# A change to a kernel

A Trainium2 kernel in raw Bass. Each change is traced through the code before it is run; then its result is given, and at the end why.

## The inputs

From the reference program:

~~~python
D_MODEL = 1024
BATCH = 1
SEQ = 512
DEPTH = 2
DA_HEADS = 4
DA_HEAD_DIM = 64
DA_V_DIM = 2 * DA_HEAD_DIM
DA_QK = 2 * DA_HEADS * DA_HEAD_DIM
DA_WIDTH = DA_HEADS * DA_V_DIM
DIL_GROUPS = ((128, 1), (512, 4), (2048, 16))
DB_HEADS = 8
DB_HEAD_DIM = 64
DB_WIDTH = DB_HEADS * DB_HEAD_DIM
N_BRANCH = 2
FFN_HIDDEN = -(-8 * D_MODEL // (3 * 256)) * 256
ROPE_THETA = 10000.0
Q_BLOCK = 128
NORM_EPS = 1e-6
SUBLN_EPS = 1e-5
NEG_INF = -1e30
IN_SIZES = [DA_QK, DA_QK, DA_WIDTH] + [DB_WIDTH] * (3 * len(DIL_GROUPS)) + [N_BRANCH * D_MODEL]
IN_COLS = sum(IN_SIZES)
CHUNK = 64
EPS = 1e-6
NEG_INF_2 = -1e30
N_MIXERS = 4
GROUP_W = D_MODEL // N_MIXERS
D_MIX = N_MIXERS * GROUP_W
HEAD_DIM = 64
POOL_WINDOWS = (2, 4, 8, 16)
N_POOL_GROUPS = len(POOL_WINDOWS)
POOL_GROUP = GROUP_W // N_POOL_GROUPS
CA_HEADS = GROUP_W // HEAD_DIM
CA_LEFT_CHUNKS = 8
CA_MAX_REL = 256
CA_REL_SIZE = CHUNK + CA_MAX_REL
SA_HEADS = GROUP_W // HEAD_DIM
IDX_HEADS = 8
IDX_DIM = 64
MLA_HEADS = 4
def setup_inputs(seed=0):
    out = dict(first_inputs(seed))
    for name, value in second_inputs(seed + 1).items():
        if name != "x":
            out[name + "_2"] = value
    return out
def setup_inputs(seed=0):
    import zlib
    import numpy as np
    out = dict(_drawn_inputs(seed))
    spreads = {}
    factors = {'t5_table_2': 6.379,
     'b_mod_2': 3.206,
     'g_mix_2': 5.669,
     'pool_scale_2': 5.902,
     'ca_rel_2': 6.601,
     'mla_g_cq_2': 8.0,
     'mla_g_ckv_2': 8.0,
     'mla_w_uq_2': 3.475,
     'g_group_2': 5.748,
     'g_ffn_2': 5.739}
    for name, (base, spread) in spreads.items():
        noise = np.random.default_rng([zlib.crc32(name.encode()), seed]).standard_normal(out[name].shape)
        drawn = base * np.exp(spread * noise) if base else spread * noise
        out[name] = jnp.asarray(drawn.astype(out[name].dtype))
    for name, factor in factors.items():
        out[name] = (out[name] * factor).astype(out[name].dtype)
    return out
~~~

## The kernel

This version passes the check below. Parts that the changes do not touch are left out, as marked.

~~~python
import math
from contextlib import ExitStack
import numpy as np
import concourse.bass as bass
from concourse import mybir
F32 = mybir.dt.float32
F32R = mybir.dt.float32r
ACT = mybir.ActivationFunctionType
ALU = mybir.AluOpType
AX = mybir.AxisListType.X
P = 128
DEPTH = 2
SEQ = 512
DM = 1024
KT = DM // P
# ... lines 16 to 40 left out
class Ring:
    def __init__(self, full, read):
        self.full, self.read, self.n = full, read, len(full)
    def slot(self, u):
        return u % self.n
    def turn(self, u, i, K):
        assert K % self.n == 0
        return u // self.n if i is None else i * (K // self.n) + u // self.n
    def is_full(self, u, i=None, K=0):
        return self.full[u % self.n], self.turn(u, i, K) + 1
    def is_free(self, u, i=None, K=0):
        return self.read[u % self.n], self.turn(u, i, K) + 1
# ... lines 53 to 57 left out
        return self.read[u % self.n]
BY_DVE = (2, 5, 7)
Z = 19
Z_ORDER = (2, 7, 6, 3, 4, 5, 11, 12, 13, 14, 15, 16, 0, 1, 8, 9, 10, 17, 18)
Z_FRONT = 12
# ... lines 63 to 69 stand in the diff
TURN_AT = {10: [("ca", 0)], 11: [("ca", 1), ("ca", 2)], 12: [("ca", 3)], 13: [("pool", 0)], 14: [("ml", 0)], 15: [("pool", 1)],
           16: [("ml", 1)], 17: [("pool", 2)], 18: [("ml", 2)], 19: [("pool", 3)], 20: [("ml", 3)], 22: [("sa", 0)], 24: [("sa", 1)],
           26: [("sa", 2)], 28: [("sa", 3)]}
OUT_AT = {21: [0], 22: [1], 23: [2], 24: [3], 25: [4], 26: [5], 27: [6], 28: [7]}
OUT_K = (0, 1, 2, 3, 6, 7)
REST_K = (4, 5)
ROPE_ROWS = (0, 2, 1, 3)
Y_TILE = {"pool": 0, "ca": 2, "sa": 4, "ml": 6}
# ... lines 78 to 84 stand in the diff
    return n // (TT - 1), 1 + n % (TT - 1)
class Uses:
    def __init__(self):
        self.at, self.n = {}, 0
    def add(self, *names):
# ... lines 90 to 94 left out
def mixing_uses():
# ... lines 96 to 102 left out
    for s in range(STEPS):
# ... lines 104 to 113 left out
        if s in TILE_AT:
            g.add(TILE_AT[s])
# ... lines 116 to 135 left out
class Chain:
    def __init__(self, eng, sem):
        self.eng, self.sem, self.n, self.loop = eng, sem, 0, None
    def __call__(self, ins):
# ... lines 140 to 142 left out
        if self.loop is not None:
# ... lines 144 to 147 left out
        self.loop, self.before = (i, K), self.n
# ... lines 149 to 152 left out
def shared(pool_sem, dve_sem, before=0):
# ... lines 154 to 159 left out
def counted(sem, before=0):
# ... lines 161 to 163 left out
def program(nc, t, out):
    ctx = ExitStack()
    with ctx:
        def sb(name, shape, where=ctx, dtype=F32):
            return where.enter_context(nc.sbuf_tensor(name, shape, dtype))
# ... lines 169 to 172 left out
        def sem(name):
            return ctx.enter_context(nc.semaphore(name))
# ... lines 175 to 191 left out
        o_high, o_rest, ob_rest, od_rest = (sem(n) for n in ("o_high", "o_rest", "ob_rest", "od_rest"))
# ... lines 193 to 224 left out
        G, S, T = Ring(G_full, G_read), Ring(S_full, S_read), Ring(T_full, T_read)
        O = Ring(O_full, O_read)
        psG = ctx.enter_context(nc.psum_tensor("psG", [P, 2, 512], F32))
        psS = ctx.enter_context(nc.psum_tensor("psS", [P, 2, 1024], F32))
# ... lines 229 to 231 left out
        ident, ones = sb("ident", [P, P]), sb("ones", [P, P])
# ... lines 233 to 264 left out
        def next_loads(sp, first, total=None, slots=range(RING)):
            for j in slots:
                if total is not None:
# ... lines 268 to 282 left out
        def load_chunk(sp, w, l, c, at=None):
            sp.dma_start(wring[:, c % RING, :, :], w[l, c if at is None else at]).then_inc(w_full[c % RING], 16)
        def next_chunks(sp, w, l, c, times, also=None):
            with sp.Fori(0, times) as i:
                for j in range(RING):
# ... lines 288 to 290 left out
                    if also is not None:
                        also(i, j)
        def cut_high(act, c, i=None, Kc=0):
            until(act, w_full[c % RING], 16 * (c // RING + 1) if i is None else i * (16 * Kc // RING) + 16 * (c // RING + 1))
# ... lines 295 to 306 left out
        def cut_rest(pool, c, i=None):
            until(pool, w_high, c + 1 if i is None else i * RING + (c + 1))
            pool.tensor_tensor(wLo[:, c % CUTS, :, :], wring[:, c % RING, :, :], wHi[:, c % CUTS, :, :], ALU.subtract).then_inc(w_cut[c % CUTS], 1)
        def cut_rests(pool, first, last):
            times = (last - first) // RING
# ... lines 312 to 315 left out
            for c in range(first + times * RING, last):
                cut_rest(pool, c)
        def gemm(pe, u, c, rhs, kts, i=None, Ku=0, Kc=0, start=True, stop=True, ready=None, used=True):
            pe.wait_ge(w_cut[c % CUTS], c // CUTS + 1 if i is None else i * (Kc // CUTS) + (c // CUTS + 1))
            if start:
                pe.wait_ge(*G.is_free(u, i, Ku))
            hi, lo = rhs
            for j, k in enumerate(kts):
                for n, (w, r) in enumerate(((wHi, hi), (wLo, hi), (wHi, lo))):
                    if ready is not None and n != 1:
                        pe.wait_ge(*ready(j)[n // 2])
                    mm = pe.matmul(psG[:, G.slot(u), :], w[:, c % CUTS, k, :], r(j),
# ... lines 328 to 346 left out
        def norm_pe(pe, tt, q0, n):
            pe.wait_ge(*T.is_free(tt))
            for j in range(n):
                pe.wait_ge(sq_full, q0 + j + 1)
                mm = pe.matmul(psT[:, T.slot(tt), :], ones[:, :], sq[:, (q0 + j) % 2, :], start=(j == 0), stop=(j == n - 1))
# ... lines 352 to 357 left out
        def norm_act_squares(act, st, tt, src, n, ready=None):
            for j in range(n):
                if ready is not None:
# ... lines 361 to 368 left out
                st.n += 1
            st.ends[st.n - 1] = tt
        def quarter_sums(pe, tt, parts, start=True, stop=True):
            for a in range(TT):
                for j, s in enumerate(parts):
# ... lines 374 to 389 stand in the diff
                mm = pe.matmul(psT[:, T.slot(tt), a * P:(a + 1) * P], spread[:, a, :], inv(tt), start=True, stop=True)
            mm.then_inc(rstd_full, 1)
        def norm_act_quarters(act, tt, width=DM):
            act.wait_ge(*T.is_full(tt))
# ... lines 394 to 397 left out
        def norm_dve_quarters(dve, tt, n, r, begun=False):
# ... lines 399 to 441 left out
        GK_DA, TK_DA, GK_DL = 6, 6, 14
        UK = 2 * DL
        TK_DL = 2 + 2 * UK
        g_Q0, g_DA = 0, 3
        d_GATE, d_VT, d_Q, d_K, d_OUT, d_V = range(GK_DA)
        g_DL = g_DA + (DA_HEADS - 1) * GK_DA + 3
# ... lines 448 to 455 left out
        t_N3, t_N4, t_X = t_N2 + 1, t_N2 + 2, t_N2 + 3
# ... lines 457 to 463 left out
        banks = [psT[:, 0, :], psT[:, 1, :], psG[:, 0, :], psG[:, 1, :]] + [psS[:, n // 2, 512 * (n % 2):512 * (n % 2) + 512] for n in range(4)]
        with nc.Block() as block:
            @block.sync
            def _(sp):
                sp.dma_start(ident[:, :], t["ident"]).then_inc(const_in, 16)
# ... lines 469 to 483 left out
            def _(dve):
# ... lines 485 to 495 left out
                for n in range(2):
                    dve.wait_ge(pro_row, n + 1)
                    dve.tensor_scalar(e_sb[0:HEADS, 0, 512 * n:512 * n + 512], psS[0:HEADS, 0, 512 * n:512 * n + 512], -1.0, None, ALU.mult).then_inc(pro_ev, 1)
                end = REL_AT + REL
                for n in range(DEPTH):
                    e = e_sb[0:HEADS, 1 + n, :]
                    dve.wait_ge(pro_row, n + 3)
                    did(dve.tensor_scalar(e[:, REL_AT:end], psS[0:HEADS, 1, 512 * n:512 * n + REL], -1.0, None, ALU.mult))
# ... lines 504 to 506 left out
            def _(act):
# ... lines 508 to 515 left out
            def _(pool):
                next_rest(pool, (0, 1))
            @block.tensor
            def _(pe):
# ... lines 520 to 523 left out
                for a in range(TT):
                    pe.wait_ge(xin[a], 16)
                    for k in range(KT):
                        mm = pe.transpose(banks[k][:, a * P:(a + 1) * P], xin_sb[:, a, k * P:(k + 1) * P], ident[:, :])
# ... lines 528 to 534 left out
                for n in range(2):
                    pe.matmul(psS[0:HEADS, 0, 512 * n:512 * n + 512], t5[0:32, :], t5_pick[0:32, 512 * n:512 * n + 512],
# ... lines 537 to 539 left out
                for n in range(DEPTH):
                    for j in range(3):
                        rows = min(P, REL - j * P)
                        at = REL - j * P - rows
                        mm = pe.matmul(psS[0:HEADS, 1, 512 * n + at:512 * n + at + rows], ca_rel[0:rows, n, j, :],
# ... lines 545 to 548 left out
        with nc.Fori(0, DEPTH) as l:
            with nc.Block() as block:
                @block.sync
                def _(sp):
# ... lines 553 to 568 left out
                    for n in range(2 * FT + 2, MODS):
                        for _ in range(2):
# ... lines 571 to 576 left out
                    next_chunks(sp, w, l, c, (CH1 - c) // RING)
                    next_loads(sp, l * CH1 + CH1, CH1)
                    next_landed(sp)
                @block.tensor
                def _(pe):
# ... lines 582 to 588 stand in the diff
                        def project(d, c):
                            gemm(pe, g_DA + d, CH1_DA + c, h, all_k, i, GK_DA, 4)
                        def scores(n):
                            if n < 2:
                                pe.wait_ge(*S.is_free(n, i, 4))
                            else:
                                pe.wait_ge(p_full, i * 4 + n - 1)
                            for c in range(2):
                                for k in (kHi, kLo):
                                    mm = pe.matmul(psS[:, S.slot(n), c * 512:(c + 1) * 512], qBoth[:, c, n * P:(n + 1) * P], k[:, c, :],
                                                   start=k is kHi, stop=k is kLo)
                            mm.then_inc(S.filled(n), 1)
                        def turn(n):
                            u = t_DA + n
                            pe.wait_ge(a_full, i * 4 + n + 1)
                            pe.wait_ge(*T.is_free(u, i, TK_DA))
                            for c in range(TT):
                                mm = pe.transpose(psT[:, T.slot(u), c * P:(c + 1) * P], Ad[:, n % 2, c * P:(c + 1) * P], ident[:, :])
# ... lines 607 to 611 left out
                        v = g_DA + d_VT
                        pe.wait_ge(vT_full, i + 1)
                        pe.wait_ge(*G.is_free(v, i, GK_DA))
                        for c in range(TT):
                            mm = pe.transpose(psG[:, G.slot(v), c * P:(c + 1) * P], vT[:, 0, c * P:(c + 1) * P], ident[:, :])
                        mm.then_inc(G.filled(v), 1)
                        scores(2)
                        turn(0)
# ... lines 620 to 626 stand in the diff
                        turn(3)
# ... lines 628 to 634 stand in the diff
                        mm.then_inc(G.filled(o), 1)
                        half = KT // 2
                        if not last:
                            gemm(pe, g_DA + d_V, CH1_DA + 6, h, range(half), i, GK_DA, 4, stop=False, used=False)
                        pe.wait_ge(osq_full, i + 1)
                        for b in range(2):
                            u = t_DA + 4 + b
                            pe.wait_ge(*T.is_free(u, i, TK_DA))
                            pe.matmul(psT[:, T.slot(u), 0:256], ones[:, :], sq[:, 1, 256 * b:256 * b + 256], start=True, stop=True)\
                              .then_inc(T.filled(u), 1)
                        if not last:
                            gemm(pe, g_DA + d_V, CH1_DA + 6, (tiles(hHi, half), tiles(hLo, half)), range(half, KT), i, GK_DA, 4, start=False)
# ... lines 647 to 649 left out
                    with pe.Fori(0, DL_PAIRS) as i:
                        def tile(j, c):
                            gemm(pe, g_DL + j, CH1_DL + c, h, all_k, i, GK_DL, 12)
                        def turn_v(n, ring, ps, u, K):
                            pe.wait_ge(vT_full, i * 3 + (DA_HEADS + n + 1))
                            pe.wait_ge(*ring.is_free(u, i, K))
                            for c in range(TT):
                                mm = pe.transpose(ps[:, ring.slot(u), c * P:(c + 1) * P], vT[:, (n + 1) % 2, c * P:(c + 1) * P], ident[:, :])
# ... lines 658 to 664 left out
                        turn_v(2, G, psG, g_DL + 10, GK_DL)
                        def scores(p):
                            heads = [(s_DL + 2 * p + n, 64 * n) for n in range(2)]
                            for u, b in heads:
                                pe.wait_ge(*S.is_free(u, i, UK))
                            for g in range(3):
                                k0, width = (0, SEQ) if g == 0 else (SEQ + P * (g - 1), P)
                                at = 0 if g == 0 else p * P
                                for u, b in heads:
                                    mm = pe.matmul(psS[:, S.slot(u), k0:k0 + width], qk[b:b + 64, 2 * g, p * P:(p + 1) * P],
# ... lines 675 to 677 left out
                        def turn(n):
                            u = t_DL + 2 + 2 * n
                            pe.wait_ge(a_full, i * UK + (4 * DA_HEADS + n + 1))
                            for part, chunks in ((0, range(4)), (1, range(4, 6))):
                                pe.wait_ge(*T.is_free(u + part, i, TK_DL))
                                for c in chunks:
                                    mm = pe.transpose(psT[:, T.slot(u + part), (c % 4) * P:(c % 4 + 1) * P],
                                                      Pm[:, n % 3, c * P:(c + 1) * P], ident[:, :])
                                mm.then_inc(T.filled(u + part), 1)
                        def values(p):
                            for part in (2, 3):
                                pe.wait_ge(*T.is_read(t_DL + 2 + 4 * p + part, i, TK_DL))
                            if p == 0:
                                pe.wait_ge(v_full, i * 3 + 3)
                                pe.wait_ge(*G.is_free(g_DL + 13, i, GK_DL))
                            for c in range(6):
                                for n in (2 * p, 2 * p + 1):
                                    b = 64 * (n % 2)
                                    v = Vt[:, 0, c, b:b + 64] if c < 4 else Vt[:, c - 3, p, b:b + 64]
                                    mm = pe.matmul(psG[b:b + 64, G.slot(g_DL + 13), p * P:(p + 1) * P], v,
# ... lines 698 to 712 left out
                    with pe.Fori(0, 2) as i:
                        for j in range(4):
                            gemm(pe, g_AB + 2 * j, CH1_AB + j, (tiles(oaHi), tiles(oaLo)), range(4), i, 8, 4, ready=None if j else both(counted(o_high), counted(o_rest)))
                            gemm(pe, g_AB + 2 * j + 1, CH1_AB + j, (tiles(obHi), tiles(obLo)), range(4, 8), i, 8, 4, ready=None if j else both(counted(o_high, DA_HEADS), counted(ob_rest)))
# ... lines 717 to 726 stand in the diff
                    with pe.Fori(0, 2) as i:
                        for j in range(4):
                            for part in range(3):
# ... lines 730 to 739 stand in the diff
                    credits(act, T)
                    act.sem_inc(w_high, CUTS)
                    norm_act_quarters(act, t_N1)
                    act.preload_act_table(ACT.Exp)
# ... lines 744 to 752 left out
                    def value_tile(u, i, nth, Ku=0):
                        act.wait_ge(*G.is_full(u, i, Ku))
                        act.activation(vT[:, 0, :], psG[:, G.slot(u), :], ACT.Copy).then_inc(vT_full, 1)
# ... lines 756 to 768 left out
                    for j in range(2):
                        act.wait_ge(*G.is_full(g_Q0 + j))
                        rope_turn(j, psG[:, G.slot(g_Q0 + j), :], j + 1)
# ... lines 772 to 776 left out
                    def attend(i, last):
                        def expo(n):
# ... lines 779 to 781 left out
                            for c in range(2):
                                ins = act.activation(Pd[:, n % 2, c, :], psS[:, S.slot(n), c * 512:(c + 1) * 512], ACT.Exp,
# ... lines 784 to 790 left out
                        def next_rope(j, d):
                            u = g_DA + d
                            act.wait_ge(*G.is_full(u, i, GK_DA))
                            rope_turn(j, psG[:, G.slot(u), :], i * 2 + j + 3)
                            follow(act, CH1_DA + 4 + j, u, i, 4, GK_DA)
# ... lines 796 to 798 left out
                        u = g_DA + d_GATE
                        act.wait_ge(*G.is_full(u, i, GK_DA))
                        act.activation(gates[:, i, :], psG[:, G.slot(u), :], ACT.Copy).then_inc(G.emptied(u), 1)
                        follow(act, CH1_DA + 3, u, i, 4, GK_DA)
                        u = g_DA + d_VT
                        act.wait_ge(*G.is_full(u, i, GK_DA))
                        act.activation(Vt[:, 0, :, :], psG[:, G.slot(u), :].rearrange("p (c d) -> p c d", c=TT), ACT.Copy).then_inc(G.emptied(u), 1)
# ... lines 806 to 808 left out
                        if not last:
                            next_rope(0, d_Q)
                        out_T(1)
                        out_T(2)
                        if not last:
                            cut_q(i * 2 + 3)
                        out_T(3)
                        if not last:
                            next_rope(1, d_K)
                        u = g_DA + (d_Q if last else d_OUT)
                        act.wait_ge(*G.is_full(u, i, GK_DA))
                        act.activation(sq[:, 1, :], psG[:, G.slot(u), :], ACT.Square).then_inc(osq_full, 1)
                        act.activation(oaT[:, i, :], psG[:, G.slot(u), :], ACT.Copy).then_inc(G.emptied(u), 1)
                        if not last:
# ... lines 823 to 829 left out
                        if not last:
                            u = g_DA + d_V
                            value_tile(u, i, i + 2, GK_DA)
                            follow(act, CH1_DA + 6, u, i, 4, GK_DA)
# ... lines 834 to 838 left out
                    with act.Fori(0, DL_PAIRS) as i:
# ... lines 840 to 843 left out
                        def values_T(j, n):
                            act.wait_ge(*G.is_full(g_DL + j, i, GK_DL))
                            o, s = vT[:, (n + 1) % 2, :], psG[:, G.slot(g_DL + j), :]
# ... lines 847 to 856 left out
                        def gate(j, n):
                            act.wait_ge(*G.is_full(g_DL + j, i, GK_DL))
                            act.activation(gates[:, i * 3 + (4 + n), :], psG[:, G.slot(g_DL + j), :], ACT.Copy).then_inc(G.emptied(g_DL + j), 1)
                        act.preload_act_table(ACT.Exp)
                        for j in range(6):
                            act.wait_ge(*G.is_full(g_DL + j, i, GK_DL))
                            follow(act, CH1_DL + j, g_DL + j, i, 12, GK_DL)
                            rope_turn(j % 2, psG[:, G.slot(g_DL + j), :], i * 6 + (2 * DA_HEADS + j + 1))
# ... lines 865 to 874 left out
                        values_out(2, G, psG, g_DL + 10, GK_DL)
# ... lines 876 to 897 left out
                        act.activation(obT[:, i, :].rearrange("p (t r) -> p r t", r=DL),
                                       psG[:, G.slot(g_DL + 13), :].rearrange("p (r t) -> p r t", r=DL), ACT.Copy).then_inc(G.emptied(g_DL + 13), 1)
# ... lines 900 to 914 left out
                    norm_act_squares(act, st, t_N3, lambda j: xT[:, j, :], KT, lambda j: act.wait_ge(*shared(x_full, xd_full)(j)))
                    norm_act_quarters(act, t_N3)
# ... lines 917 to 920 left out
                    with act.Fori(0, FT // 2) as i:
                        for j in range(2):
                            act.wait_ge(hid_full, i * 2 + j + 1)
                            act.wait_ge(*G.is_full(g_GU + 2 * j, i, 4))
                            act.activation(sl[:, j, :], psG[:, G.slot(g_GU + 2 * j), :], ACT.Silu).then_inc(G.emptied(g_GU + 2 * j), 1)
# ... lines 926 to 934 left out
                    norm_act_squares(act, st, t_X, tiles(xT), KT, lambda j: act.wait_ge(*shared(x_full, xd_full, 1)(j)))
                @block.gpsimd
                def _(pool):
# ... lines 938 to 955 left out
                def _(dve):
# ... lines 957 to 1014 left out
                    for j in range(2):
                        u = g_Q0 + j
                        dve.wait_ge(*G.is_full(u))
                        rope_add(j, psG[:, G.slot(u), :], G.is_read(u), j + 1, qk[:, j, :], False)
# ... lines 1019 to 1022 left out
                    def attend(i, last):
                        def largest(n):
                            until(dve, *S.is_full(n, i, 4))
                            did(dve.tensor_reduce(stat[:, n % 2, 0:2], psS[:, S.slot(n), :].rearrange("p (c k) -> p c k", c=2),
# ... lines 1027 to 1038 left out
                        def next_rope(j, d):
                            u = g_DA + d
                            until(dve, *G.is_full(u, i, GK_DA))
                            rope_add(j, psG[:, G.slot(u), :], G.is_read(u, i, GK_DA), i * 2 + j + 3, qk[:, j, :], False)
# ... lines 1043 to 1052 left out
                        if not last:
                            next_rope(0, d_Q)
# ... lines 1055 to 1069 left out
                    with dve.Fori(0, DL_PAIRS) as i:
                        did.enter(i, 8)
                        for j in range(6):
                            until(dve, *G.is_full(g_DL + j, i, GK_DL))
                            n = i * 6 + (2 * DA_HEADS + j + 1)
                            rope_add(j % 2, psG[:, G.slot(g_DL + j), :], G.is_read(g_DL + j, i, GK_DL), n, qk[:, j, :], j != 1)
                            until(dve, qk_full, n)
                            dve.sem_inc(rot_free, 1)
                        def largest(n):
# ... lines 1079 to 1081 left out
                            dve.tensor_tensor_reduce(Sm[:, s, :], psS[:, S.slot(u), 0:DL_KEYS], mask[:, n // 2, :], 1.0, -3.0e38,
# ... lines 1083 to 1098 left out
                    with dve.Fori(0, 2) as i:
                        did.enter(i, 8)
                        for j in range(4):
                            until(dve, sg_full, i * 4 + j + 1)
                            for b in range(2):
                                u = g_AB + 2 * j + b
                                until(dve, *G.is_full(u, i, 8))
                                dve.tensor_tensor(t2[:, b, :], psG[:, G.slot(u), :], sgs[:, j % 2, b, :], ALU.mult).then_inc(G.emptied(u), 1)
# ... lines 1107 to 1114 left out
                    def branch(g0, tt, r, gain, n, buf):
                        add_none(dve, did)
                        with dve.Fori(0, 2) as i:
                            did.enter(i, 4)
                            for j in range(4):
                                add_square(dve, did, j)
                                until(dve, *G.is_full(g0 + j, i, 4))
                                ps = psG[:, G.slot(g0 + j), :]
# ... lines 1123 to 1138 left out
                    normed(t_N3, 10, V1_FFNPRE, 1)
                    def modulate(j, i=None):
                        until(dve, mod_in[j % 2], 16 * (j // 2 + 1) if i is None else i * 32 + 16 * (j // 2 + 1))
# ... lines 1142 to 1145 left out
                    with dve.Fori(0, FT // 2) as i:
                        did.enter(i, 7)
                        for j in range(2):
# ... lines 1149 to 1151 left out
                            dve.tensor_tensor(sl[:, j, :], sl[:, j, :], psG[:, G.slot(u), :], ALU.mult).then_inc(G.emptied(u), 1)
# ... lines 1153 to 1209 left out
        t_N1, t_N2, t_X = tr["N1"], tr["N2"], tr["X"]
# ... lines 1211 to 1215 left out
        def psO(u):
            return psS[:, O.slot(u), 512:1024]
        with nc.Fori(0, DEPTH) as l:
            with nc.Block() as block:
                @block.sync
                def _(sp):
# ... lines 1222 to 1244 left out
                    next_loads(sp, l * CH2 + (DEPTH * CH1 + CH2), CH2)
                    next_landed(sp)
                @block.tensor
                def _(pe):
# ... lines 1249 to 1255 stand in the diff
                    def first_half(name):
                        gemm(pe, g[name], CH2_Z + z_pos[name], h, range(half), stop=False, used=False)
                    def second_half(name):
                        gemm(pe, g[name], CH2_Z + z_pos[name], (tiles(hHi, half), tiles(hLo, half)), range(half, KT), start=False)
                    def turn_values(name):
                        n, u = ("v6", "v15", "v16").index(name), tr[name]
                        pe.wait_ge(vT_full, n + 1)
                        pe.wait_ge(*T.is_free(u))
                        for c in range(TT):
                            mm = pe.transpose(psT[:, T.slot(u), c * P:(c + 1) * P], vT[:, n % 2, c * P:(c + 1) * P], ident[:, :])
                        mm.then_inc(T.filled(u), 1)
                    def index_scores(n):
# ... lines 1268 to 1273 left out
                        for b in range(2):
                            pe.wait_ge(*S.is_free(s_IDX + 2 * n + b))
                        for b in range(2):
                            u = s_IDX + 2 * n + b
                            pe.matmul(psS[:, S.slot(u), 0:nk], iq[64 * b:64 * b + 64, hp, qt * P:(qt + 1) * P],
                                      ik[64 * b:64 * b + 64, 0:nk], start=True, stop=True).then_inc(S.filled(u), 1)
                    for at, name in enumerate(Z_ORDER[:Z_FRONT]):
# ... lines 1281 to 1287 left out
                        if at == 3:
                            turn_values("v6")
                            pe.wait_ge(aux_in, 112)
                            for b in range(2):
                                pe.wait_ge(*S.is_free(s_KR + b))
                                pe.matmul(psS[:, S.slot(s_KR + b), 0:512], kr_pick[:, b, :], vT[:, 0, :], start=True, stop=True)\
                                  .then_inc(S.filled(s_KR + b), 1)
                    turn_values("v15")
                    def scores(p):
# ... lines 1297 to 1310 left out
                        for b in range(2):
                            pe.wait_ge(*S.is_free(s_ATT + 2 * p + b))
                        for b in range(2):
                            u = s_ATT + 2 * p + b
                            mm = pe.matmul(psS[:, S.slot(u), 0:nk], q[64 * b:64 * b + 64, :], k[64 * b:64 * b + 64, :],
# ... lines 1316 to 1318 left out
                        if kind == "ml":
                            for b in range(2):
                                u, r = s_ATT + 2 * p + b, 64 * b + 32 * hp
                                pe.matmul(psS[:, S.slot(u), 0:nk], qr[r:r + 32, cols], kr[r:r + 32, 0:nk], start=False, stop=True)\
                                  .then_inc(S.filled(u), 1)
                    def turn(p):
                        for n in (2 * p, 2 * p + 1):
                            pe.wait_ge(p_full, n + 1)
                            pe.wait_ge(*T.is_free(tr[n]))
                            for c in range(pair(p)[1] + 1):
                                mm = pe.transpose(psT[:, T.slot(tr[n]), c * P:(c + 1) * P], Pm[:, n % 4, c * P:(c + 1) * P], ident[:, :])
                            mm.then_inc(T.filled(tr[n]), 1)
                    def values(p):
# ... lines 1332 to 1342 left out
                        if hp == 0:
                            pe.wait_ge(*O.is_free(u))
# ... lines 1345 to 1351 left out
                    def small(name, parts, n=SEQ, at=0, first=True, last=True):
                        u = g[name]
                        if first:
                            pe.wait_ge(*G.is_free(u))
                        for j, (w, r) in enumerate(parts):
                            mm = pe.matmul(psG[:, G.slot(u), at:at + n], w, r, start=(j == 0), stop=(j == len(parts) - 1))
                        if last:
# ... lines 1359 to 1370 left out
                    def pool_mix(qt):
# ... lines 1372 to 1374 left out
                        pe.wait_ge(*O.is_free(u))
# ... lines 1376 to 1379 left out
                    def turn_mixed(name):
                        y, u = y_of(*name), g[name]
                        pe.wait_ge(y_full, done.index(name) + 1)
                        pe.wait_ge(*G.is_free(u))
                        for j in range(2):
                            mm = pe.transpose(psG[:, G.slot(u), j * P:(j + 1) * P], y[:, j * P:(j + 1) * P], ident[:, :])
# ... lines 1386 to 1388 left out
                    for s in range(STEPS):
# ... lines 1390 to 1395 left out
                        if s == 7:
                            first_half(TILE_AT[s])
                            for j, name in enumerate(("SQ", "SK")):
                                pe.wait_ge(inv_full, j + 2)
                                pe.wait_ge(*T.is_free(tr[name]))
# ... lines 1401 to 1404 left out
                            second_half(TILE_AT[s])
# ... lines 1406 to 1408 left out
                        if s in TILE_AT and s != 7:
                            tile(TILE_AT[s])
                        if s == 0:
                            turn_values("v16")
                        if s == 5:
                            norm_pe_quarters(pe, tr["CQ"], q_CQ, 2)
                        if s == 6:
                            norm_pe_quarters(pe, tr["CK"], q_CK, 1)
# ... lines 1417 to 1425 left out
                    def squares_of(j):
                        if j == 0:
                            pe.wait_ge(*T.is_free(t_N2))
# ... lines 1429 to 1431 left out
                    for qt in range(TT):
                        pe.wait_ge(*G.is_read(g["sa", qt]))
                    for j in range(KT):
                        at = 2 * (j % 4)
# ... lines 1436 to 1443 stand in the diff
                    with pe.Fori(0, 2) as i:
                        for j in range(4):
                            for part in range(3):
                                ks = range(8) if part < 2 else range(FT - 16)
# ... lines 1448 to 1453 stand in the diff
                    st = Squares()
                    credits(act, T)
                    def shifted(n0, col):
                        for j in range(KT):
# ... lines 1458 to 1463 left out
                    def copy(name, out, s=None, scale=1.0):
                        u = g[name]
                        act.wait_ge(*G.is_full(u))
                        act.activation(out, psG[:, G.slot(u), :] if s is None else s, ACT.Copy, scale=scale).then_inc(G.emptied(u), 1)
# ... lines 1468 to 1473 left out
                    def tile(name):
                        u = g[name]
                        if name in (6, 15, 16):
                            n = (6, 15, 16).index(name)
                            act.wait_ge(*G.is_full(u))
                            act.activation(vT[:, n % 2, :], psG[:, G.slot(u), :], ACT.Copy).then_inc(vT_full, 1)
                            act.wait_ge(vT_full, n + 1)
                            act.sem_inc(G.emptied(u), 1)
                        elif name == 7:
                            act.wait_ge(*G.is_full(u))
                            for b, out in ((0, ik), (64, sak)):
                                for at in (0, 64):
                                    ins = act.activation(out[at:at + 64, :], psG[b:b + 64, G.slot(u), :], ACT.Copy)
# ... lines 1487 to 1504 left out
                    def index_relu(n):
# ... lines 1506 to 1509 left out
                        act.activation(relu[:, n % 4, 0:nk], psS[:, S.slot(s_IDX + n), 0:nk], ACT.Relu).then_inc(S.emptied(s_IDX + n), 1)
                    for at, name in enumerate(Z_ORDER[:Z_FRONT]):
                        first, second = INDEX_AT.get(at, (None, None))
                        if first is not None:
# ... lines 1514 to 1518 left out
                        if second is not None:
# ... lines 1520 to 1533 left out
                    def latent():
# ... lines 1535 to 1538 left out
                        for j in range(2):
                            name = ("v01", "v23")[j]
                            copy(name, Vml[:, 2 * j:2 * j + 2, :, 0:64],
                                 psG[:, G.slot(g[name]), :].rearrange("p (c h d) -> p c h d", c=2, h=HEADS))
                    def mixed(name):
# ... lines 1544 to 1546 left out
                        for j in range(2):
                            act.activation(hHi[:, k + j, qt * P:(qt + 1) * P], psG[:, G.slot(u), j * P:(j + 1) * P], ACT.Copy,
                                           scale=gain16[:, k + j:k + j + 1]).then_inc(o_high, 1)
                    for s in range(STEPS + 1):
                        if s == 0:
                            value_rows("v15")
                        if s - 1 in TILE_AT:
                            tile(TILE_AT[s - 1])
# ... lines 1555 to 1597 left out
                    with act.Fori(0, FT // 2) as i:
                        for j in range(2):
                            act.wait_ge(hid_full, i * 2 + j + 1)
                            act.wait_ge(*G.is_full(g_GU2 + 2 * j, i, 4))
                            act.activation(tmp[:, j, :], psG[:, G.slot(g_GU2 + 2 * j), :], ACT.Silu).then_inc(G.emptied(g_GU2 + 2 * j), 1)
# ... lines 1603 to 1611 left out
                def _(pool):
# ... lines 1613 to 1645 left out
                    def combine(n):
                        _, qt, hp = pair(n // 2)
# ... lines 1648 to 1653 left out
                    for s in range(STEPS + 1):
                        if s - 1 in TILE_AT:
                            c = CH2_Z + z_pos[TILE_AT[s - 1]] + CUTS
# ... lines 1657 to 1681 left out
                def _(dve):
# ... lines 1683 to 1725 left out
                    for b, table in enumerate((c16, s16)):
                        dve.wait_ge(*S.is_full(s_KR + b))
                        dve.tensor_tensor(tmp[:, b, :], psS[:, S.slot(s_KR + b), 0:512], table[:, :], ALU.mult).then_inc(S.emptied(s_KR + b), 1)
# ... lines 1729 to 1741 left out
                    for _ in range(TAKEN_FIRST):
                        take(taken)
                        taken += 1
                    def mixed(name):
# ... lines 1746 to 1748 left out
                        for j in range(2):
                            ins = dve.scalar_tensor_tensor(hLo[:, k + j, qt * P:(qt + 1) * P], psG[:, G.slot(u), j * P:(j + 1) * P],
                                                           gain16[:, k + j:k + j + 1], hHi[:, k + j, qt * P:(qt + 1) * P], ALU.mult, ALU.subtract)
                        ins.then_inc(G.emptied(u), 1)
                    def add_out(name, j):
                        u = g[name]
                        dve.wait_ge(*G.is_full(u))
                        dve.scalar_tensor_tensor(xT[:, j, :], psG[:, G.slot(u), :], modc[:, 2 * KT + j:2 * KT + j + 1], xT[:, j, :],
                                                 ALU.mult, ALU.add).then_inc(G.emptied(u), 1)
                    def lowest(p):
                        kind, qt, hp = pair(p)
                        nk = P * (qt + 1)
                        for n in (2 * p, 2 * p + 1):
# ... lines 1762 to 1770 left out
                            dve.tensor_tensor_reduce(Sm[:, n % 4, 0:nk], psS[:, S.slot(u), 0:nk], table, 1.0, -FILL, ALU.add, ALU.min,
# ... lines 1772 to 1786 left out
                    for s in range(STEPS + 1):
# ... lines 1788 to 1791 left out
                        if s == 8:
# ... lines 1793 to 1804 left out
                            for j, (name, table) in enumerate((("qr", c16), ("qrot", s16))):
                                u = g[name]
                                dve.wait_ge(*G.is_full(u))
                                dve.scalar_tensor_tensor(sq[:, j, :], psG[:, G.slot(u), :], -(96 ** -0.5), table[:, :],
# ... lines 1809 to 1820 left out
                        for _ in range(TAKE_AT.get(s, 0)):
# ... lines 1822 to 1828 left out
                    def add_branch(g0, col, n):
                        add_none(dve, did)
                        with dve.Fori(0, 2) as i:
                            did.enter(i, 4)
                            for j in range(4):
# ... lines 1834 to 1836 left out
                                dve.scalar_tensor_tensor(xk, psG[:, G.slot(g0 + j), :], modc[:, bass.ds(i * 4 + (col + j), 1)], xk,
# ... lines 1838 to 1843 left out
                    with dve.Fori(0, FT // 2) as i:
                        did.enter(i, 2)
                        for j in range(2):
# ... lines 1847 to 1849 left out
                            dve.tensor_tensor(tmp[:, j, :], tmp[:, j, :], psG[:, G.slot(u), :], ALU.mult).then_inc(G.emptied(u), 1)
# ... lines 1851 to 1857 left out
        with nc.Block() as block:
            rows = [psS[:, 0, :], psS[:, 1, :], psG[:, :, :].rearrange("p a b -> p (a b)"), psT[:, :, :].rearrange("p a b -> p (a b)")]
            @block.scalar
            def _(act):
# ... lines 1862 to 1869 left out
            def _(pe):
                for k in range(KT):
                    pe.wait_ge((h_high, h_full)[k % 2], k // 2 + 1)
                    for a in range(TT - 1):
                        mm = pe.transpose(rows[a][:, k * P:(k + 1) * P], x_out[:, k, a * P:(a + 1) * P], ident[:, :])
# ... lines 1875 to 1877 left out
                pe.transpose(psT[:, 1, 0:P], inv(0), ident[:, :]).then_inc(rstd_full, 1)
                pe.wait_ge(rs_full, 1)
                for k in range(KT):
                    mm = pe.transpose(rows[TT - 1][:, k * P:(k + 1) * P], x_out[:, k, (TT - 1) * P:TT * P], ident[:, :])
                mm.then_inc(o_full, 1)
            @block.vector
            def _(dve):
# ... lines 1885 to 1899 left out
            def _(sp):
# ... lines 1901 to 1905 left out
def constants():
# ... lines 1907 to 1932 left out
    return {
        "ident": np.eye(P, dtype=f),
# ... lines 1935 to 2055 left out
~~~

## The check

Each version is built for the chip and then run in the instruction-level simulator with its race detector on. The run must end, and the outputs must be finite and agree with the reference within bounds. A version can fail by a data race, a semaphore race, a deadlock, NaN or inf, wrong values, a read of memory that it has not written, or a refusal by the build. The simulator fills memory that was never written with NaN and refuses most reads of bytes that still belong to an earlier tile. The race detector takes semaphore waits and drains, with what follows from them, as order. Queue order serves between TensorE's matmuls and transposes, except in the row-tile case below; on another engine it does not order a compute instruction's write after an earlier compute instruction's read, whatever the distance. It also counts as data races, when nothing orders them, two engines on one PSUM bank and 32-partition quadrant, reads included; two matmuls from different row tiles of one tiling mode into one bank and quadrant; and two Pool instructions in which different Q7 cores both read or both write the same 16 partitions, the cores being counted from each operand's start partition. A wait on an engine's compute instruction covers its earlier compute instructions. Most reads of SBUF or PSUM bytes last written under another tensor's name are refused, padding included.

## Change 1, to the kernel above

~~~diff
--- before.py
+++ after.py
@@ -63,7 +63,7 @@
 MIXERS = ("ca", "ml", "sa")
 PAIRS = 2 * TT * len(MIXERS)
 STEPS = 29
-TILE_AT = {0: 0, 1: 1, 2: 8, 3: 9, 4: 10, 7: 17, 9: 18}
+TILE_AT = {0: 0, 1: 1, 2: 8, 3: 9, 4: 10, 7: 17, 12: 18}
 POOL_AT = {10: 0, 12: 1, 14: 2, 16: 3}
 DONE_AT = {4: ("ca", 0), 6: ("ca", 1), 8: ("ca", 2), 10: ("ca", 3), 11: ("pool", 0), 12: ("ml", 0), 13: ("pool", 1), 14: ("ml", 1),
            15: ("pool", 2), 16: ("ml", 2), 17: ("pool", 3), 18: ("ml", 3), 20: ("sa", 0), 22: ("sa", 1), 24: ("sa", 2), 26: ("sa", 3)}
@@ -78,7 +78,7 @@
 INDEX_AT = {4: (0, 1), 5: (2, 3), 6: (4, 5), 7: (6, 7), 8: (8, 9), 9: (10, 11)}
 ROUNDS = TOPK // 8
 TAKEN_FIRST = 8
-TAKE_AT = {**{n: 4 for n in (0, 1, 2, 3, 4, 9)}, 7: 3, **{n: 2 for n in range(10, 14)}, **{n: 1 for n in (5, 6, 8, 14, 15)}}
+TAKE_AT = {**{n: 4 for n in (0, 1, 2, 3, 4, 12)}, 7: 3, **{n: 2 for n in (9, 10, 11, 13)}, **{n: 1 for n in (5, 6, 8, 14, 15)}}
 def pair(p):
     return MIXERS[p // (2 * TT)], p % (2 * TT) // 2, p % 2
 def head_pair(n):
@@ -374,16 +374,21 @@
                     mm = pe.matmul(psT[32 * a:32 * a + 32, T.slot(tt), 0:P], ones[:, 0:32], s[:, a * P:(a + 1) * P],
                                    start=start and j == 0, stop=stop and j == len(parts) - 1)
             return mm
+        def keep_awake(pe, n, out=None):
+            for _ in range(n):
+                pe.matmul(psS[:, 0, 0:P] if out is None else out, ident[:, :], ident[:, :], start=True, stop=True)
         def norm_pe_sum(pe, tt, n):
             pe.wait_ge(acc_full, KT * n)
             pe.wait_ge(*T.is_free(tt))
             quarter_sums(pe, tt, (acc, squares[1])).then_inc(T.filled(tt), 1)
-        def norm_pe_quarters(pe, tt, q0, n):
+        def norm_pe_quarters(pe, tt, q0, n, awake=0):
             pe.wait_ge(*T.is_free(tt))
             for j in range(n):
                 pe.wait_ge(sq_full, q0 + j + 1)
                 mm = quarter_sums(pe, tt, (sq[:, (q0 + j) % 2, :],), j == 0, j == n - 1)
                 mm.then_inc(sq_used if j < n - 1 else T.filled(tt), 1)
+                if j < n - 2:
+                    keep_awake(pe, awake)
         def norm_pe_spread(pe, tt, r):
             pe.wait_ge(inv_full, r + 1)
             for a in range(TT):
@@ -582,7 +587,9 @@
                     h = tiles(hHi), tiles(hLo)
                     all_k = range(KT)
                     pe.sem_inc(T.filled(t_N1), 1)
+                    keep_awake(pe, 6)
                     norm_pe_spread(pe, t_N1, 0)
+                    keep_awake(pe, 5)
                     for j in range(3):
                         gemm(pe, g_Q0 + j, CH1_DA + j, h, all_k, ready=None if j else h_done(0))
                     def attend(i, last):
@@ -620,7 +627,13 @@
                         scores(3)
                         if not last:
                             project(d_Q, 4)
+                        o = g_DA + (d_Q if last else d_OUT)
+                        if last:
+                            pe.wait_ge(*G.is_free(o, i, GK_DA))
+                            keep_awake(pe, 10, psG[:, G.slot(o), 0:P])
                         turn(1)
+                        if last:
+                            keep_awake(pe, 9, psG[:, G.slot(o), 0:P])
                         turn(2)
                         if not last:
                             project(d_K, 5)
@@ -628,7 +641,6 @@
                         pe.wait_ge(*T.is_read(t_DA + 2, i, TK_DA))
                         pe.wait_ge(*T.is_read(t_DA + 3, i, TK_DA))
                         pe.wait_ge(*G.is_read(v, i, GK_DA))
-                        o = g_DA + (d_Q if last else d_OUT)
                         pe.wait_ge(*G.is_free(o, i, GK_DA))
                         for c in range(TT):
                             mm = pe.matmul(psG[:, G.slot(o), :], Vt[:, 0, c, :], PTa[:, c, :], start=(c == 0), stop=(c == TT - 1))
@@ -717,10 +729,15 @@
                     with pe.Fori(0, 2) as i:
                         for j in range(4):
                             gemm(pe, g_WO + j, CH1_WO + j, h, all_k, i, 4, 4, ready=None if j else both(*[counted(mg_full, 2)] * 2))
+                    keep_awake(pe, 6)
                     norm_pe_sum(pe, t_N2, 1)
+                    keep_awake(pe, 5)
                     norm_pe_spread(pe, t_N2, 1)
-                    norm_pe_quarters(pe, t_N3, 0, KT)
+                    keep_awake(pe, 11)
+                    norm_pe_quarters(pe, t_N3, 0, KT, 3)
+                    keep_awake(pe, 5)
                     norm_pe_spread(pe, t_N3, 2)
+                    keep_awake(pe, 5)
                     with pe.Fori(0, FT // 2) as i:
                         for j in range(4):
                             gemm(pe, g_GU + j, CH1_GU + j, h, all_k, i, 4, 4, ready=None if j else h_done(1))
@@ -730,10 +747,13 @@
                                 ks = range(8) if part < 2 else range(FT - 16)
                                 gemm(pe, g_DN + j, CH1_DN + 3 * j + part, (tiles(hidHi, 8 * part), tiles(hidLo, 8 * part)), ks, i, 4, 12,
                                      start=part == 0, stop=part == 2, ready=None if j else both(*[counted(hid_full, 2 + 8 * part)] * 2))
+                    keep_awake(pe, 6)
                     norm_pe_sum(pe, t_N4, 2)
+                    keep_awake(pe, 5)
                     norm_pe_spread(pe, t_N4, 3)
+                    keep_awake(pe, 11)
                     assert T.slot(t_X) == T.slot(t_N1)
-                    norm_pe_quarters(pe, t_X, KT, KT)
+                    norm_pe_quarters(pe, t_X, KT, KT, 3)
                 @block.scalar
                 def _(act):
                     st = Squares()
@@ -1249,7 +1269,9 @@
                     h = tiles(hHi), tiles(hLo)
                     all_k = range(KT)
                     pe.sem_inc(T.filled(t_N1), 1)
+                    keep_awake(pe, 6)
                     norm_pe_spread(pe, t_N1, 0)
+                    keep_awake(pe, 5)
                     half = KT // 2
                     def tile(name):
                         gemm(pe, g[name], CH2_Z + z_pos[name], h, all_k, ready=None if z_pos[name] else h_done(0))
@@ -1436,8 +1458,11 @@
                         gemm(pe, g[f"rest{j}"], CH2_WR + j // 4, (tiles(hHi, REST_K[0]), tiles(hLo, REST_K[0])), (at, at + 1))
                         if j >= 1:
                             squares_of(j - 1)
+                    keep_awake(pe, 4)
                     squares_of(KT - 1)
+                    keep_awake(pe, 5)
                     norm_pe_spread(pe, t_N2, 3)
+                    keep_awake(pe, 7)
                     with pe.Fori(0, FT // 2) as i:
                         for j in range(4):
                             gemm(pe, g_GU2 + j, CH2_GU + j, h, all_k, i, 4, 4, ready=None if j else h_done(1))
@@ -1448,6 +1473,7 @@
                                 gemm(pe, g_DN2 + j, CH2_DN + 3 * j + part, (tiles(hidHi, 8 * part), tiles(hidLo, 8 * part)), ks, i, 4, 12,
                                      start=part == 0, stop=part == 2, ready=None if j else both(*[counted(hid_full, 2 + 8 * part)] * 2))
                     assert T.slot(t_X) == T.slot(t_N1)
+                    keep_awake(pe, 11)
                     norm_pe_sum(pe, t_X, 1)
                 @block.scalar
                 def _(act):
~~~

### Trace

1. The hunks in order.
- `TILE_AT` moves z tile 18 from step 9 to step 12. This touches the G ring numbering, the wait points of ACT and Pool (`s - 1 in TILE_AT`), and the time at which PE reads `hHi`/`hLo`.
- `TAKE_AT` exchanges the counts of steps 9 and 12.
- `keep_awake` is new: n matmuls `ident` x `ident` into `psS[:, 0, 0:P]` or a given output.
- `norm_pe_quarters` gains `awake`.
- First program, PE: fillers around the N1 spread; in the last `attend`, `o` is computed earlier with an extra `G.is_free(o)` and fillers into psG; fillers around N2, N3, N4 and X.
- Second program, PE: fillers around the N1 spread, around the last squares, before GU2 and before the X sum.

2. `keep_awake` operands. `ident` is [128,128] F32 in SBUF, loaded in the prologue and already used there by PE transposes. The output is 128 fp32 columns, 512 bytes in one bank of `psS`. A matmul may read SBUF and write PSUM, so it is legal. `start=True` clears `has_written` over that bank and the quadrants written. The Trainium skill (PSUM) says this reaches only that 2 KiB bank, so open groups in psT are untouched.

3. Does a filler inside `norm_pe_quarters` break its sum? The group lives in `psT[32 * a:32 * a + 32, T.slot(tt), 0:P]`. With n=8 the fillers run for j=0..5, three each, into psS. Banks differ, and `mm.then_inc` stays on the sum's matmul. The callers with n=2 and n=1 keep `awake=0`. Closed by the `psS[:, 0, 0:P]` default.

4. Do the psS fillers meet a reader? At the start of each block the previous block is over. The first `scores` then writes psS by PE itself, in TensorE queue order. Before N2 of the first program, `turn(n)` has waited for every `a_full`, each following the softmax of scores that DVE read from psS, and G work after it depends on those values. In the second program, `turn(p)` waits for `p_full` up to the last n, downstream of DVE's `Sm` reduction. `psO` is columns 512:1024, another bank than 0:128. No printed reader is left.

5. Fillers in the last `attend`: `o = g_DA + d_Q` = 3 + 2 = 5 within the trip, slot 1. The preceding slot-1 use is d_GATE at 3; `v = g_DA + d_VT` = 4 is slot 0. Could the early `pe.wait_ge(*G.is_free(o, i, GK_DA))` deadlock before `turn(1)`? ACT empties the gate bank with `act.activation(gates[:, i, :], ...)` before it reaches V and `out_T(1)`, so the credit does not depend on `turn(1)`. Fillers go to columns 0:128 of slot 1, nothing signals filled, and the real product begins with `start=(c == 0)`. Clean.

6. `TAKE_AT` sum. Before: 6 steps x 4 = 24, plus 3, plus 4 x 2 = 8, plus 5 = 40. After: steps 0-4 and 12 give 24, 3, steps 9, 10, 11, 13 give 8, then 5 = 40. The total is unchanged. Through step 9 the count falls by 2; the index work's own deadlines are in left-out lines.

7. Tile 18 at step 12: who reads what? PE runs `tile(TILE_AT[s])`, that is `gemm(pe, g[name], CH2_Z + z_pos[name], h, all_k, ready=None if z_pos[name] else h_done(0))`. `h = tiles(hHi), tiles(hLo)` and `all_k = range(KT)`, so it reads all eight 128-row tiles, all 512 columns, of both buffers. `z_pos` of 18 is last and nonzero, so `ready=None`: no wait concerns the contents of h.

8. Are those buffers still the normed input at step 12? ACT's `mixed` writes `hHi[:, k + j, qt * P:(qt + 1) * P]` with `.then_inc(o_high, 1)`; DVE's `mixed` writes `hLo[:, k + j, ...]`. `Y_TILE["ca"]` is 2, so these land in tiles 2 and 3. `TURN_AT` gives 10: ca0; 11: ca1, ca2; 12: ca3. Before the change the last tile ran at step 9, ahead of the first turn at 10, and the wait of `mixed` on the turned G bank also covered PE's reads of h. Now three turns precede step 12.

9. Run it by the ring. Call the G uses ca0 = u, ca1 = u+1, ca2 = u+2. `turn_mixed` of ca2 waits for ca0's slot to be emptied, which DVE does after its `scalar_tensor_tensor` reading `hHi`, itself after ACT's write. So columns 0:128 of hHi and hLo tiles 2 and 3 already hold the ca mix when tile 18 is projected. Its contraction over k=2,3 then takes mixer output in place of the normed input: wrong in every schedule.

10. Are the accesses at least ordered? If tile 18 takes the next G use, it waits for ca1 emptied. Nothing in that covers ca2, whose ACT write goes to `hHi[:, 2:4, 256:384]` and DVE write to the same hLo columns. If ca3 is turned first, tile 18 waits for ca2 emptied and ca3's writes are the open ones (columns 384:512). Could `p_full` or an S credit order them by accident? The printed gemm waits are `w_cut` and `G.is_free`; some of the step's other waits are in left-out lines. The gemm's waits do not order PE's read after the latest turn's ACT/DVE writes, so a race is the likely report. Even ca1's order comes only from the ring.

11. Ring numbering at step 12: tile and turn now share a step for the first time. The order in `mixing_uses` is left out; neighbouring uses fall in different slots, so no printed line shows a cycle. ACT reads tile 18 at the start of its step 13, and PE reaches step 12 before that.

12. Weighing. The fillers look sound. Moving tile 18 past steps 10 and 11 makes PE read hHi/hLo while ACT and DVE overwrite them with mixer outputs. Wrong values follow on every schedule; the race detector should speak first, on PE's read against the `mixed` writes. Wrong values are the alternative if hidden waits happen to order them. The forecast is a data race.

Verdict before the run: it fails with a data race (chance of passing: 4 in 100).

### Result

The version failed with a data race.

~~~text
RaceCondition: Single-core race (core 0)
READ(hHi_49) without proper synchronization with prior op WRITE(hHi_49) which is Activation instruction #1365, but this READ is only synchronized with Activation instructions through #1364.
Prior Instruction I-7431 : ACT Activation wait:S[G_full0]>=15 out=[dt.float32r@hHi_49_set+1280:[[4096, 128], [1, 128]]] in=[dt.float32@psG_set:[[1024, 128], [1, 128]], 0, dt.float32@gain16_set+2:[[8, 128], [1, 1]], 0] func=ActivationFunctionType.Copy  update:S[o_high]++1
Current Instruction I-5913 :  PE Matmult out=[dt.float32@psG_set+512:[[1024, 128], [1, 512]]] in=[dt.float32r@hHi_49_set+1024:[[4096, 128], [1, 512]], dt.float32r@wHi_set+256:[[2048, 128], [1, 128]]] start_tensor_calc=False stop_tensor_calc=False tile_size=(128, 128) tile_position=(0, 0) 
~~~

## Trying a fix

Step 10 found it: `hHi_49_set+1280` is tile 2, columns from 256, ca2's write, Activation #1365; PE's `+1024` read is tile 18 at k=2, ordered only through #1364. The repair must project tile 18 before the first turn, at step 10; waiting would leave step 9's overwritten input.

~~~diff
--- before.py
+++ after.py
@@ -64,5 +64,5 @@
 PAIRS = 2 * TT * len(MIXERS)
 STEPS = 29
-TILE_AT = {0: 0, 1: 1, 2: 8, 3: 9, 4: 10, 7: 17, 12: 18}
+TILE_AT = {0: 0, 1: 1, 2: 8, 3: 9, 4: 10, 7: 17, 9: 18}
 POOL_AT = {10: 0, 12: 1, 14: 2, 16: 3}
 DONE_AT = {4: ("ca", 0), 6: ("ca", 1), 8: ("ca", 2), 10: ("ca", 3), 11: ("pool", 0), 12: ("ml", 0), 13: ("pool", 1), 14: ("ml", 1),
~~~

Tile 18 at step 9 again reads `hHi` and `hLo` before any `mixed` write, and the ring numbering and weight order return with it. The fillers and the shifted `TAKE_AT` counts stay: 40 takes in all, two fewer done by steps 9 to 11, equal again after 12. The remaining risk is a left-out deadline on those takes, or a filler in `psS` that meets an unprinted reader; both look unlikely. Chance of passing: 88 in 100.

The patched version passed the check.

The run confirms that projecting tile 18 in step 9 ends the race; the patched version was not run on a chip. The patch cures the fault and adds no wait. It gives up the move of tile 18 to step 12, while the fillers and the moved `TAKE_AT` counts stay. Those two parts passed together. The weight order had not changed and so did not have to return: tile 18 is the last of the z tiles in both versions. The forecast's two risks, over left-out deadlines and unprinted readers, did not show.

## Why change 1 failed

The rule comes from the check: a wait on an engine's compute instruction covers its earlier compute instructions. With `9: 18`, PE's reads of `hHi` and `hLo` precede every turn, and the wait of `mixed` on a later turned bank covers them. At step 12 that protection is gone for the writes of ca 0, ca 1 and ca 2, which are turned before the tile is read.

A chip would be harmed: by the code's slot credits, ca 0's columns are already replaced when tile 18 reads them, so its projection is wrong even without the race. That is not run.

The trace in hindsight. The forecast was right, and by the true cause. Steps 8 to 10 decided it, and they hold: tile 18 falls behind the turns of ca 0, ca 1 and ca 2.

The open choice in steps 10 and 11 is settled. The tile sits in slot 1 and ca 2 in slot 0, which fits the case "If tile 18 takes the next G use"; the reported race is with ca 2, not ca 3. The judgement on the fillers (steps 3 to 5) and the doubt about the moved takes' deadlines (step 6) rested partly on left-out lines; the patched version keeps both and passes.

To carry over. When a projection is moved to a later step of a software pipeline, list who reuses its input buffers in the steps it now passes. At step 12 no wait kept those writers off the input of tile 18; its gemm relied on running before the first overwrite.
